# A change to a kernel

A Trainium2 kernel in Tile. Each change is traced through the code before it is run; then its result is given, and at the end why.

## The inputs

From the reference program:

~~~python
D_MODEL = 1024
BATCH = 1
SEQ = 256
DEPTH = 2
N_HEADS_ATTN = 8
HEAD_DIM = 64
N_KV_GROUPS = 2
HEADS_PER_GROUP = N_HEADS_ATTN // N_KV_GROUPS
D_ATTN = N_HEADS_ATTN * HEAD_DIM
D_KV = N_KV_GROUPS * HEAD_DIM
D_CONV = D_MODEL - D_ATTN
CONV_WIDTH = 3
CMP_BLOCK = 32
CMP_STRIDE = 16
CMP_OVERLAP = CMP_BLOCK // CMP_STRIDE
CMP_HIDDEN = 256
SEL_BLOCK = 64
SEL_RATIO = SEL_BLOCK // CMP_STRIDE
N_SELECT = 16
WINDOW = 512
Q_BLOCK = 128
ROPE_THETA = 500000.0
ROPE_DIM = HEAD_DIM // 4
D_FF = 2816
N_GATES = 3 * N_HEADS_ATTN
D_IN_PROJ = D_ATTN + 6 * D_KV + N_GATES + 3 * D_CONV
EPS = 1e-6
NEG_INF = -1e30
FORCE_SCORE = 1e9
MAX_POS_OFFSET = 1024
SCALE = 1.0 / math.sqrt(HEAD_DIM)
DEPTH_2 = 4
N_MIXERS = 3
ALPHA = (2.0 * DEPTH_2) ** 0.25
BETA = (8.0 * DEPTH_2) ** -0.25
LN_EPS = 1e-5
HEAD_NORM_EPS = 1e-6
HGRN_EXPAND = 128
HGRN_HEADS = D_MODEL // HGRN_EXPAND
HGRN_DK = HGRN_EXPAND
HGRN_DV = D_MODEL // HGRN_HEADS
HGRN_CHUNK = 64
MLSTM_HEADS = 8
MLSTM_CONV = 4
def setup_inputs(seed=0):
    out = dict(first_inputs(seed))
    for name, value in second_inputs(seed + 1).items():
        if name != "x":
            out[name + "_2"] = value
    return out
def setup_inputs(seed=0):
    import zlib
    import numpy as np
    out = dict(_drawn_inputs(seed))
    spreads = {}
    factors = {'cmp_pe_k': 8.0,
     'cmp_pe_v': 3.654,
     'hgrn_norm_w_2': 8.0,
     'hgrn_lb_logits_2': 8.0,
     'mlstm_norm_w_2': 8.0,
     's5_a_re_2': 64.0,
     's5_a_im_2': 55.808,
     's5_log_dt_2': 64.0,
     's5_b_re_2': 64.0,
     's5_b_im_2': 64.0,
     's5_c_re_2': 64.0,
     's5_c_im_2': 64.0}
    for name, (base, spread) in spreads.items():
        noise = np.random.default_rng([zlib.crc32(name.encode()), seed]).standard_normal(out[name].shape)
        drawn = base * np.exp(spread * noise) if base else spread * noise
        out[name] = __import__('jax').numpy.asarray(drawn.astype(out[name].dtype))
    for name, factor in factors.items():
        out[name] = (out[name] * factor).astype(out[name].dtype)
    return out
~~~

## The kernel

This version passes the check below. Parts that the changes do not touch are left out, as marked.

~~~python
import math
from contextlib import ExitStack
import numpy as np
import concourse.bass as bass
import concourse.tile as tile
from concourse import mybir
P = 128
F32 = mybir.dt.float32
F32R = mybir.dt.float32r
BF = mybir.dt.bfloat16
I32 = mybir.dt.int32
U8 = mybir.dt.uint8
AF = mybir.ActivationFunctionType
OP = mybir.AluOpType
AX = mybir.AxisListType
PSUM = bass.MemoryType.PSUM
D = 1024
S = 256
# ... lines 19 to 22 left out
EPS = 1e-6
# ... lines 24 to 26 left out
TS5 = 2
NJ = S // TS5
# ... lines 29 to 32 left out
def _constants():
# ... lines 34 to 47 left out
    r = np.arange(P)
    c["vcm"] = 0.5 * ((r // 15)[:, None] == np.arange(8)[None, :]) * (r < 120)[:, None]
    d = p % 64
    inv = 500000.0 ** (-(np.arange(8) * 2.0) / 16.0)
    c["freq"] = np.where(d < 16, inv[d % 8], 0.0)[:, None]
    rot = np.zeros((P, P))
    for m_ in range(P):
        if m_ % 64 < 8:
            rot[m_ + 8, m_] = -1.0
        elif m_ % 64 < 16:
            rot[m_ - 8, m_] = 1.0
    c["rot"] = rot
    c["bd"] = ((p // 16)[:, None] == (p // 16)[None, :]).astype(np.float64)
# ... lines 61 to 70 stand in the diff
_COFF, _n = {}, 0
for _k, _v in _CONST.items():
    _COFF[_k] = (_n, _v.shape[1])
    _n += _v.shape[1]
_CONST_ARR = np.concatenate([_CONST[k] for k in _CONST], axis=1).astype(np.float32)
def _ws(w):
    *b, k, n = w.shape
# ... lines 78 to 80 left out
def _xs(w):
    *b, k, n = w.shape
# ... lines 83 to 88 left out
def layout(inp):
    I = {k: np.asarray(v) for k, v in inp.items()}
# ... lines 91 to 118 left out
    cg = I["conv_out_norm"].reshape(2, 4, P).transpose(0, 2, 1)
# ... lines 120 to 143 left out
    gb = np.zeros((P, 2), np.float32)
# ... lines 145 to 149 left out
    o["s5_o"] = _xs(np.concatenate([w[:, a + i * 512:a + (i + 1) * 512] for i in range(2) for a in (0, D)], axis=-1))
    pp = lambda a: a[0].reshape(32, 2, 64).transpose(1, 2, 0).reshape(P, 32)
    ld = np.broadcast_to(I["s5_log_dt_2"][0].reshape(32, 2, 1), (32, 2, 64)).transpose(1, 2, 0).reshape(P, 32)
    dsk = I["s5_d_2"][0].reshape(8, P).T
    o["s5_s"] = np.ascontiguousarray(np.concatenate([pp(I["s5_a_re_2"]), pp(I["s5_a_im_2"]), ld, dsk], axis=1))
    bb = lambda a: a[0].reshape(32, 2, 64, 16).transpose(1, 2, 0, 3).reshape(P, 512)
    cc = lambda a: a[0].reshape(32, 2, 16, 64).transpose(1, 3, 0, 2).reshape(P, 512)
    o["s5_bc"] = np.ascontiguousarray(np.stack(
        [bb(I["s5_b_re_2"]), bb(I["s5_b_im_2"]), cc(I["s5_c_re_2"]), cc(I["s5_c_im_2"])], axis=0))
    return {k: np.ascontiguousarray(v) for k, v in o.items()}
TAG = {
    "bc": "bc", "xn": "nt", "tp": "nt", "tl": "nt", "yh": "nt", "hm": "nt", "junk": "jk",
    "silu": "f2", "hf": "f2", "hh": "fh", "hl": "fh",
# ... lines 163 to 175 stand in the diff
class Program:
    def __init__(self, tc, ctx, d, out):
        self.tc, self.d, self.out = tc, d, out
        self.nc = nc = tc.nc
# ... lines 180 to 185 stand in the diff
        for h in range(2):
            t = self.cst.tile([P, D], F32, name=f"x{h}")
            nc.sync.dma_start(t, d["x"][h * P:(h + 1) * P])
            self.x.append(t)
        c = self.cst.tile([P, _CONST_ARR.shape[1]], F32, name="consts")
        nc.scalar.dma_start(c, d["cst"])
        self.c = {k: c[:, o:o + n] for k, (o, n) in _COFF.items()}
        self.ident = self.c["ident"]
        self.identb = self.cst.tile([P, P], BF, name="identb")
        nc.vector.tensor_copy(self.identb, self.ident)
        self.mqb = self.cst.tile([P, P], BF, name="mqb")
# ... lines 197 to 199 left out
    def t(self, shape, name, dt=F32):
        tag = TAG[name]
        return self.ap.tile(shape, dt, name=name, tag=tag, bufs=RING[tag])
    def sm(self, n, dt=F32, p=P):
        return self.ap.tile([p, n], dt, name="sm", tag="sm", bufs=RING["sm"])
    def bank(self, tag="ba"):
        return self.ps.tile([P, 512], F32, name="bank", tag=tag, bufs=RING[tag])
    def raw(self, src):
        n = src.shape[-1]
        t = self.wp.tile([P, 1024], F32, name="raw", tag="raw", bufs=RING["raw"])
        self.nc.sync.dma_start(t[:, :n], src)
        return t[:, :n]
    def panel(self, src, a):
        nc = self.nc
        r = self.raw(src)
        n = src.shape[-1]
        hi = self.wp.tile([P, 1024], F32R, name="whi", tag="whi", bufs=RING["whi"])[:, :n]
        lo = self.wp.tile([P, 1024], F32R, name="wlo", tag="wlo", bufs=RING["wlo"])[:, :n]
        nc.scalar.activation(hi, r, AF.Copy)
        nc.vector.tensor_sub(lo, r, hi.bitcast(F32))
        return hi.rearrange("p (a b) -> p a b", a=a), lo.rearrange("p (a b) -> p a b", a=a)
    def mm3(self, out, lh, ll, rh, rl, start, stop):
        mm = self.nc.tensor.matmul
        mm(out, lh, rh, start=start, stop=False)
        mm(out, lh, rl, start=False, stop=False)
        mm(out, ll, rh, start=False, stop=stop)
    def gemm_ws(self, xT, srcs):
        b = self.bank("gb")
        for f in range(2):
            wh, wl = self.panel(srcs[f], 8)
            for k in range(8):
                self.mm3(b[:, f * S:f * S + S], wh[:, k], wl[:, k], xT[0][:, k, :], xT[1][:, k, :], k == 0, k == 7)
        return b
    def gemm_xs(self, xT, srcs, nk=2, n=512):
        bs = [self.bank("gb"), self.bank("gb")]
        last = srcs.shape[0] - 1
        for i in range(last + 1):
            src = srcs[i]
            wh, wl = self.panel(src, nk)
            for half in range(2):
                t = slice(half * P, half * P + P)
                for k in range(nk):
                    kk = i * nk + k
                    self.mm3(bs[half][:, :n], xT[0][:, kk, t], xT[1][:, kk, t], wh[:, k, :], wl[:, k, :],
                             kk == 0, i == last and k == nk - 1)
        return bs
    def bcast(self, vec, n, scale=None):
        t = self.t([P, n], "bc")
        self.nc.sync.dma_start(t, bass.AP(tensor=vec.tensor, offset=vec.offset, ap=[[0, P], [1, n]]))
# ... lines 249 to 255 left out
    def rstd(self, ss, scale, eps, n=1):
        t = self.sm(n)
        self.nc.vector.tensor_scalar(t, ss, scale, eps, op0=OP.mult, op1=OP.add)
# ... lines 259 to 262 left out
    def transpose_in(self, xn, xT, half, k0s=(0, 4)):
        nc = self.nc
        t = slice(half * P, half * P + P)
        for k0 in k0s:
# ... lines 267 to 281 left out
        xT = self.new_xT()
# ... lines 283 to 321 left out
        xT = self.new_xT()
# ... lines 323 to 327 left out
        acc, pend = [], None
# ... lines 329 to 358 left out
        xT = self.pre_rms(d[f + "_pre"][l])
        acc = self.ffn(xT, d[f + "_g"][l], d[f + "_u"][l], d[f + "_d"][l])
# ... lines 361 to 363 left out
        xT = self.plain_T()
        acc = self.ffn(xT, d["ffn3_g"][l], d["ffn3_u"][l], d["ffn3_d"][l])
        self.post_ln(acc, d["ln_g"][l, 1], d["ln_b"][l, 1])
    def scr(self, n, dt=F32):
        if self.scr_at + n > 512 or self.scr_tile is None:
            self.scr_tile, self.scr_at = self.t([P, 512], "scr"), 0
        t = self.scr_tile[:, self.scr_at:self.scr_at + n]
        self.scr_at += n
        return t if dt == F32 else t.bitcast(dt)
    def round_(self, x, scale, n):
        k = self.scr(n)
        self.nc.vector.tensor_scalar(k, x, scale, MAGIC, op0=OP.mult, op1=OP.add)
# ... lines 376 to 411 left out
    def rope_tables(self):
# ... lines 413 to 415 left out
        nc.scalar.dma_start(pi, bass.AP(tensor=pos.tensor, offset=pos.offset, ap=[[0, P], [1, S]]))
# ... lines 417 to 421 left out
        self.rs = self.cst.tile([P, S], F32, name="ropes")
        r, k = self.t([P, S], "angr"), self.t([P, S], "angk")
        self.sincos(ang, self.rc, self.rs, r, k)
    def rope(self, raw, out, n):
        nc = self.nc
        b = self.bank()
        bv = b.rearrange("p (a t) -> p a t", a=2)
        for i in range(n):
            nc.tensor.matmul(bv[:, i], self.c["rot"], raw[:, i], start=True, stop=True)
        t = self.t([P, 2, S], "rt")
        nc.vector.tensor_mul(t[:, :n], bv[:, :n], self.rs[:, None, :].to_broadcast([P, n, S]))
        nc.vector.tensor_mul(out, raw, self.rc[:, None, :].to_broadcast([P, n, S]))
        nc.vector.tensor_add(out, out, t[:, :n])
    def hybrid(self, l):
        nc, d, c = self.nc, self.d, self.c
        xT = self.pre_rms(d["mix_pre"][l])
        par = self.t([P, 436], "nsas")
        nc.sync.dma_start(par[:, :d["nsa_s"].shape[-1]], d["nsa_s"][l])
        w2k, w2v = par[:, 0:256], par[:, 256:384]
        pe = [par[:, 384:400], par[:, 400:416]]
        cw = par[:, 416:428].rearrange("p (w f) -> p w f", w=3)
# ... lines 443 to 475 stand in the diff
            for g in range(2):
                for r in range(2):
                    ps_ = slice(r * 64, r * 64 + 64)
                    if g == r:
                        base = kcv[ps_, kv, r:r + 1]
                    else:
                        base = sw[ps_, kv, 0:1]
                    src = bass.AP(tensor=base.tensor, offset=base.offset, ap=[list(base.ap[0]), [2, 16], [16, 15]])
                    nc.gpsimd.tensor_copy(X[ps_, :, g * 15:g * 15 + 15], src)
# ... lines 485 to 491 stand in the diff
                    nc.tensor.matmul(b[q:q + 32, :256], X[:, cg * 4 + jj], ws[cg][:, jj], start=jj == 0, stop=jj == 3,
                                     tile_position=(0, q))
            nc.vector.tensor_copy(part[:, kv], b[:, :256])
        b = self.bank()
        for kv in range(2):
            for ht in range(2):
                i = kv * 2 + ht
                nc.tensor.matmul(b[:, i * 30:i * 30 + 30], part[:, kv, ht * P:ht * P + P], c["sel"], start=True, stop=True)
        hv = b[:, :120]
        x2, th = self.t([P, 120], "gx2"), self.t([P, 120], "gth")
        nc.scalar.activation(x2, hv, AF.Square)
        nc.vector.tensor_scalar(x2, x2, 0.044715, 1.0, op0=OP.mult, op1=OP.add)
        nc.vector.tensor_mul(x2, x2, hv)
        nc.scalar.activation(th, x2, AF.Tanh, scale=math.sqrt(2.0 / math.pi))
        hid = self.t([P, 120], "hid")
        nc.vector.scalar_tensor_tensor(hid, th, 1.0, hv, op0=OP.add, op1=OP.mult)
        hidv = self.t([P, 2, 4, 30], "hidv")
        for ht in range(2):
            nc.vector.tensor_copy(hidv[:, ht], hid[:, 60 + ht * 30:90 + ht * 30][:, None, :].to_broadcast([P, 4, 30]))
        b = self.bank()
        for ht in range(2):
            nc.tensor.matmul(b[:, :30], w2k[:, ht * P:ht * P + P], hid[:, ht * 30:ht * 30 + 30], start=ht == 0, stop=ht == 1)
        kbd = self.sm(30)
        nc.vector.tensor_mul(kbd, b[:, :30], c["kcm"])
        b = self.bank()
        for ht in range(2):
            nc.tensor.matmul(b[:120, :64], hidv[:, ht].rearrange("p a n -> p (a n)"), w2v[:, ht * 64:ht * 64 + 64],
                             start=ht == 0, stop=ht == 1)
        vbd = self.t([P, 8, 64], "vbd")
# ... lines 521 to 526 stand in the diff
            ts = slice(half * P, half * P + P)
            nk = half + 1
            b = self.bank()
            for i in range(4):
                nc.tensor.matmul(b[:, i * 30:i * 30 + 30], qT[:, i, ts], kbd, start=True, stop=True)
            sc = self.t([P, 8, 15], "sc")
            bc15 = lambda t: t[:, half * 15:half * 15 + 15][:, None, :].to_broadcast([P, 8, 15])
            nc.vector.tensor_add(sc, b[:, :120].rearrange("p (a n) -> p a n", a=8), bc15(c["cneg"]))
            mx = self.sm(8)
            nc.vector.tensor_reduce(mx, sc, axis=AX.X, op=OP.max)
            nc.vector.tensor_sub(sc, sc, mx[:, :, None].to_broadcast([P, 8, 15]))
            nc.scalar.activation(sc, sc, AF.Exp)
# ... lines 539 to 547 left out
            pcT = self.t([P, P], "pcT")
            nc.scalar.activation(pcT[:120], b[:120, :P], AF.Copy)
            PT = [self.t([P, 2, 4, P], "PT") for _ in range(2 * nk)]
            kw = nk * P
            for i in range(4):
                bks = [self.bank(), self.bank()]
                for g in range(2):
                    gs = slice(g * 64, g * 64 + 64)
                    bv = bks[g][:, :2 * kw].rearrange("p (a k) -> p a k", a=2)
                    nc.tensor.matmul(bv, qr[gs, i, ts], kr[gs, :, :kw], start=True, stop=False)
                for g in range(2):
                    bv = bks[g][:, :2 * kw].rearrange("p (a k) -> p a k", a=2)
                    nc.tensor.matmul(bv[:, :, kw - P:kw], self.identb, self.mqb[:, None, :].to_broadcast([P, 2, P]),
                                     start=False, stop=True)
                nm, den = self.sm(4), self.sm(4)
                Ps = []
                for g in range(2):
                    bv = bks[g][:, :2 * kw].rearrange("p (a k) -> p a k", a=2)
# ... lines 566 to 575 left out
                for br in range(2):
                    b = self.bank()
                    for kb in range(nk):
                        for g in range(2):
                            if br == 0 and kb == 0:
# ... lines 581 to 583 left out
                            nc.tensor.transpose(b[:, (kb * 2 + g) * P:(kb * 2 + g + 1) * P], Ps[g][:, br, kb * P:kb * P + P], self.ident)
                    for kb in range(nk):
                        src = b[:, kb * 256:kb * 256 + 256].rearrange("p (g t) -> p g t", g=2)
                        dst = PT[br * nk + kb][:, :, i]
                        if br == 0:
                            nc.scalar.activation(dst, src, AF.Copy)
# ... lines 590 to 599 stand in the diff
            for i in range(4):
                nc.tensor.matmul(ob[:, i * P:i * P + P], vbdf[:120, i * P:i * P + P], pcT[:120], start=False, stop=i == 3)
            sq = self.t([P, 512], "sqa")
            nc.scalar.activation(sq, ob, AF.Square)
            y = self.t([P, 4, P], "ya")
            nc.vector.tensor_mul(y, ob.rearrange("p (i t) -> p i t", i=4), again[:, :, None].to_broadcast([P, 4, P]))
            nc.scalar.activation(aT[0][:, :, ts], y, AF.Copy)
            nc.vector.tensor_sub(aT[1][:, :, ts], y, aT[0][:, :, ts].bitcast(F32))
            b = self.bank()
            for i in range(4):
                nc.tensor.matmul(b[:, 0:1], sq[:, i * P:i * P + P], c["ones"], start=i == 0, stop=i == 3)
            ss = self.sm(1)
# ... lines 612 to 615 left out
        for j in range(2):
# ... lines 617 to 631 left out
            yf = y.rearrange("p a t -> p (a t)")
            nc.vector.tensor_mul(yf, b3, yf)
            sq = self.t([P, 2, S], "sqc")
# ... lines 635 to 642 left out
        for half in range(2):
# ... lines 644 to 650 left out
        for n in range(2):
            ns = slice(n * 512, n * 512 + 512)
            bc = self.gemm_xs(cT, d["nsa_o"][l, n, 2:4])
# ... lines 654 to 665 left out
    def out_proj(self, yT, src):
        bs = [self.gemm_xs(yT, src[n]) for n in range(2)]
        return [[bs[0][h], bs[1][h]] for h in range(2)]
    def hgrn(self, j, i):
        nc, d, c = self.nc, self.d, self.c
        xT = self.plain_T()
        lb = oml = None
        if i > 0:
            lg = self.sm(32)
            nc.sync.dma_start(lg, d["hg_lb"])
            lv = lg.rearrange("p (h a) -> p h a", h=8)
# ... lines 677 to 695 left out
        nc.sync.dma_start(nw, bass.AP(tensor=nsrc.tensor, offset=nsrc.offset, ap=[[0, P], [1, P]]))
        att = {}
        for bt in range(2):
# ... lines 699 to 701 left out
            qt = self.t([P, 4, S], "hqt")
            fl = lambda t, u: t[:, 2 * u:2 * u + 2].rearrange("p a t -> p (a t)")
            for u in range(2):
                b = self.gemm_ws(xT, d["hg_a"][j, bt * 8 + 4 * u:bt * 8 + 4 * u + 2])
                nc.scalar.activation(fl(a, u), b, AF.Sigmoid)
                nc.scalar.activation(fl(k, u), b, AF.Sigmoid, scale=-1.0)
                if lb is not None:
                    for w in range(2):
                        h = bt * 4 + 2 * u + w
                        nc.vector.tensor_scalar(a[:, 2 * u + w], a[:, 2 * u + w], oml[:, h:h + 1], lb[:, h:h + 1], op0=OP.mult, op1=OP.add)
                        nc.vector.tensor_scalar(k[:, 2 * u + w], k[:, 2 * u + w], oml[:, h:h + 1], None, op0=OP.mult)
                b = self.gemm_ws(xT, d["hg_a"][j, bt * 8 + 4 * u + 2:bt * 8 + 4 * u + 4])
                nc.scalar.activation(fl(q, u), b, AF.Sigmoid)
# ... lines 715 to 734 stand in the diff
                kv = k.rearrange("p h (n b l) -> p (h n) b l", b=2, l=L)
                T2 = None
                if lv_ < 6:
                    T2 = self.t([P, nb], "hT")
                    nc.vector.tensor_mul(T2, Tv[:, :, 0], Tv[:, :, 1])
                nc.vector.tensor_mul(qv[:, :, 1], qv[:, :, 1], Tv[:, :, 0:1].to_broadcast([P, nb, L]))
                nc.vector.tensor_mul(kv[:, :, 0], kv[:, :, 0], Tv[:, :, 1:2].to_broadcast([P, nb, L]))
                T = T2
            b = self.bank()
            for h in range(4):
                nc.tensor.matmul(b[:, h * P:h * P + P], k[:, h, 0:P], qt[:, h, P:S], start=True, stop=True)
            X = self.t([P, 4, P], "attx")
# ... lines 747 to 749 left out
        gs = [self.t([P, D], "hg") for _ in range(2)]
        for n in range(4):
            bs = self.gemm_xs(xT, d["hg_v"][j, n])
# ... lines 753 to 762 left out
        yT = self.new_xT()
        for half in range(2):
            ob = []
            ss = self.sm(8)
            for bt in range(2):
# ... lines 768 to 778 left out
                sq = self.t([P, 4, P], "hsq")
# ... lines 780 to 784 left out
    def mlstm(self, i):
        nc, d, c = self.nc, self.d, self.c
        xT = self.plain_T()
        par = self.t([P, 436], "mls")
# ... lines 789 to 791 left out
        wh, wl = self.panel(d["ml_t"], 8)
# ... lines 793 to 799 left out
        e, z, w, acc = [self.t([8, S], "lg") for _ in range(4)]
        nc.scalar.activation(e, f, AF.Abs)
        nc.scalar.activation(e, e, AF.Exp, scale=-1.0)
# ... lines 803 to 809 left out
        nc.vector.scalar_tensor_tensor(acc, acc, 1.0, z, op0=OP.add, op1=OP.mult)
# ... lines 811 to 813 left out
        one = acc
        nc.vector.memset(one, 1.0)
        nc.vector.tensor_tensor_scan(B, one, f, 0.0, op0=OP.mult, op1=OP.add)
        nc.vector.tensor_sub(a, li, B)
        nc.vector.tensor_tensor_scan(M, one, a, 0.0, op0=OP.mult, op1=OP.max)
        nM, nm = li, f
# ... lines 820 to 822 left out
        for half in range(2):
# ... lines 824 to 827 left out
        bv = b[:, :32].rearrange("p (h a e) -> p h a e", h=2, a=2)
        nc.vector.tensor_copy(an.rearrange("p (h e) -> p h e", h=2), bv[:, :, 0])
        nc.scalar.activation(emt.rearrange("p (h e) -> p h e", h=2), bv[:, :, 1], AF.Exp)
        att = []
# ... lines 832 to 865 left out
        gs = [self.t([P, D], "mg") for _ in range(2)]
        for half in range(2):
# ... lines 868 to 878 left out
        yT = self.new_xT()
        for half in range(2):
            ob, banks = [], []
            den, ss = self.sm(8), self.sm(8)
            for h0 in (0, 3, 6):
# ... lines 884 to 895 left out
                sq = self.t([P, 3, P], "msq")
# ... lines 897 to 904 left out
            rs = self.rstd(ss, 1.0 / P, EPS, 8)
# ... lines 906 to 908 left out
    def cmul(self, orr, oi, ar, ai, br, bi, t):
        v = self.nc.vector
        v.tensor_mul(orr, ar, br)
        v.tensor_mul(t, ai, bi)
        v.tensor_sub(orr, orr, t)
        v.tensor_mul(oi, ar, bi)
        v.tensor_mul(t, ai, br)
        v.tensor_add(oi, oi, t)
    def s5_params(self):
        nc, d = self.nc, self.d
        v = nc.vector
        T = TS5
        par = self.cst.tile([P, 104], F32, name="s5par")
        nc.scalar.dma_start(par, d["s5_s"])
        self.s5d = par[:, 96:104]
# ... lines 924 to 929 left out
        keep = self.cst.tile([P, 2 * T + 1, 2, 32], F32, name="s5keep")
# ... lines 931 to 938 left out
        pr, pi_ = cs, sn
        for m in range(2, T + 1):
            nr, ni = (keep[:, 0, 0], keep[:, 0, 1]) if m == T else (self.scr(32), self.scr(32))
            self.cmul(nr, ni, pr, pi_, cs, sn, t)
            pr, pi_ = nr, ni
# ... lines 944 to 958 left out
        nr = self.scr(32)
        v.tensor_scalar(nr, ab[1][0], -1.0, None, op0=OP.add)
        cr, ci = keep[:, T + 1, 0], keep[:, T + 1, 1]
        v.tensor_mul(cr, nr, are)
        v.tensor_mul(t, ab[1][1], aim)
        v.tensor_add(cr, cr, t)
        v.tensor_mul(cr, cr, den)
        v.tensor_mul(ci, ab[1][1], are)
        v.tensor_mul(t, nr, aim)
        v.tensor_sub(ci, ci, t)
        v.tensor_mul(ci, ci, den)
# ... lines 970 to 1056 stand in the diff
            v.tensor_mul(t_, Z[1], E[1])
            v.tensor_add(W[0], W[0], t_)
            v.tensor_mul(W[1], Z[1], E[0])
            v.tensor_mul(t_, Z[0], E[1])
            v.tensor_sub(W[1], W[1], t_)
            mg = self.t([P, 8, NJ], "s5mg")
            nc.scalar.activation(mg, self.s5mag[:, prs][:, :, None].to_broadcast([P, 8, NJ]), AF.Copy)
            nc.gpsimd.memset(mg[:, :, 0:1], 0.0)
            for ri in range(2):
# ... lines 1066 to 1093 stand in the diff
                nc.vector.tensor_mul(g, za[half], g)
                hs[half].append(g)
        self.post_ln(hs, d["ln_g"][i, 0], d["ln_b"][i, 0])
# ... lines 1097 to 1110 stand in the diff
            stages = []
            for l in range(2):
                stages += [("ffn1", l), ("mix", l), ("ffn2", l)]
            for i in range(4):
                stages += [(("hgrn", "mlstm", "s5")[i % 3], i), ("ffn3", i)]
        names = [s[0] for s in stages]
# ... lines 1117 to 1122 stand in the diff
                self.hybrid(s[1])
            elif s[0] == "hgrn":
                self.hgrn(s[1] // 3, s[1])
            elif s[0] == "mlstm":
                self.mlstm(s[1])
            elif s[0] == "s5":
                self.s5(s[1])
# ... lines 1130 to 1133 left out
def build(tc, d, out, stages=None):
# ... lines 1135 to 1147 left out
~~~

## The check

Each version is built for the chip and then run in the instruction-level simulator with its race detector on. The run must end, and the outputs must be finite and agree with the reference within bounds. A version can fail by a data race, a semaphore race, a deadlock, NaN or inf, wrong values, a read of memory that it has not written, or a refusal by the build. The simulator fills memory that was never written with NaN and refuses most reads of bytes that still belong to an earlier tile. Tile gives a tile its slot at its first write; tiles of one tag take their slots in the order in which the code first writes them, while other ready work may be reordered; a deadlock over slots is found when the kernel is built.

## Change 1, to the kernel above

~~~diff
--- before.py
+++ after.py
@@ -61,10 +61,11 @@
     c["ones"] = np.ones((P, 1))
     c["mhalf"] = np.full((P, 8), -0.5)
     c["hpi"] = np.full((P, 1), math.pi / 2)
-    lv = np.zeros((P, 7, P))
-    for i in range(7):
+    s, t_ = (p % 32)[:, None], np.arange(32)[None, :]
+    c["id32"] = (s == t_).astype(np.float64)
+    lv = np.zeros((P, 5, 32))
+    for i in range(5):
         L = 1 << i
-        s, t_ = p[:, None], p[None, :]
         lv[:, i] = (s // (2 * L) == t_ // (2 * L)) & (s % (2 * L) < L) & (t_ % (2 * L) >= L)
     return c, lv.reshape(P, -1).astype(np.float32)
 _CONST, _LEVELS = _constants()
@@ -163,13 +164,13 @@
     "posi": "m2", "posf": "m2", "ang": "m2", "angr": "m2", "angk": "m2", "scr": "m2", "rt": "f2", "lvlf": "m4",
     "nsas": "par", "qT": "m4", "qrot": "m4", "kcv": "m2", "kcvsw": "m2", "kraw": "m2", "krot": "m2", "vn": "vn",
     "part": "m2", "cmpx": "m2", "gx2": "s1", "gth": "s1", "hid": "s1", "hidv": "vn", "vbd": "m2",
-    "ahi": "m4", "alo": "m4", "sc": "s1", "pcT": "s1", "PT": "m4", "prob": "fh", "sqa": "sq", "ya": "sq",
+    "w1": "m4", "ahi": "m4", "alo": "m4", "sc": "s1", "pcT": "s1", "PT": "m4", "prob": "fh", "sqa": "sq", "ya": "sq",
     "chi": "m4", "clo": "m4", "cgs": "f2", "cu": "f2", "cy": "f2", "sqc": "sqc",
-    "ha": "m4", "hk": "m4", "hq": "m4", "hqt": "m4", "att": "m2", "hT": "f2", "attx": "m2", "hv": "m4", "hg": "m4", "hsq": "sq",
+    "ha": "m4", "hk": "m4", "hq": "m4", "hqt": "m4", "att": "fh", "att32": "vn", "hT": "f2", "attx": "m2", "hv": "m4", "hg": "m4", "hsq": "sq",
     "mls": "par", "li": "vn", "lf": "vn", "lg": "m2", "mu": "f2", "my": "f2", "dm": "fh", "matt": "m2", "mv": "m4", "mg": "m4",
     "msq": "sq",
-    "s5u": "fh", "s5bc": "m2", "s5wB": "m4", "s5kb": "m2", "s5cb": "m2", "s5t": "s1", "s5bbd": "f2", "s5E": "m4", "s5et": "sq",
-    "s5Z": "m4", "s5W": "m4", "s5tmp": "m4", "s5mg": "m4", "s5y": "f2", "s5g": "f2",
+    "s5u": "m2", "s5u2": "fh", "s5bc": "m2", "s5wB": "m4", "s5kd": "m2", "s5cb": "m4", "s5t": "s1", "s5bbd": "m4", "s5bb0": "m2", "s5E": "m4",
+    "s5et": "sq", "s5Z": "m4", "s5W": "m4", "s5tmp": "nt", "s5mg": "nt", "s5y": "vn", "s5g": "f2",
 }
 RING = {"bc": 2, "nt": 2, "jk": 1, "m4": 12, "f2": 4, "fh": 4, "m2": 8, "sq": 2, "sqc": 2, "vn": 3, "s1": 8, "par": 1, "sm": 24,
         "raw": 4, "whi": 5, "wlo": 5, "gb": 3, "ba": 3, "bb": 2}
@@ -180,6 +181,7 @@
         self.cst = ctx.enter_context(tc.tile_pool(name="cst", bufs=1))
         self.wp = ctx.enter_context(tc.tile_pool(name="wp", bufs=1))
         self.ap = ctx.enter_context(tc.tile_pool(name="act", bufs=1))
+        self.dp = ctx.enter_context(tc.tile_pool(name="dram", bufs=1, space=bass.MemoryType.DRAM))
         self.ps = ctx.enter_context(tc.tile_pool(name="ps", bufs=8, space=PSUM))
         self.x = []
         self.scr_tile, self.scr_at = None, 0
@@ -443,33 +445,16 @@
         par2 = self.sm(8)
         nc.sync.dma_start(par2, d["nsa_s"][l, :, 428:436])
         cgain, again = par2[:, 0:4], par2[:, 4:8]
-        qT = self.t([P, 4, S], "qT")
-        qr = self.t([P, 4, S], "qrot")
+        w1 = [[self.t([P, 1024], "w1") for _ in range(4)] for _ in range(2)]
+        for kv in range(2):
+            for cg in range(4):
+                nc.scalar.dma_start(w1[kv][cg], d["nsa_w1"][l, kv, cg])
         b = self.gemm_ws(xT, d["nsa_a"][l, 6:8])
         kcv = self.t([P, 2, S], "kcv")
         nc.scalar.activation(kcv.rearrange("p a t -> p (a t)"), b, AF.Copy)
         sw = self.t([P, 2, S], "kcvsw")
         nc.scalar.dma_start(sw[64:128, :, 0:S - 1], kcv[0:64, :, 1:S])
         nc.scalar.dma_start(sw[0:64], kcv[64:128])
-        for i in range(2):
-            b = self.gemm_ws(xT, d["nsa_a"][l, 2 * i:2 * i + 2])
-            nc.scalar.activation(qT[:, 2 * i:2 * i + 2].rearrange("p a t -> p (a t)"), b, AF.Copy, scale=0.125)
-            self.rope(qT[:, 2 * i:2 * i + 2], qr[:, 2 * i:2 * i + 2], 2)
-        b = self.gemm_ws(xT, d["nsa_a"][l, 4:6])
-        kr_raw = self.t([P, 2, S], "kraw")
-        nc.scalar.activation(kr_raw.rearrange("p a t -> p (a t)"), b, AF.Copy)
-        kr = self.t([P, 2, S], "krot")
-        self.rope(kr_raw, kr, 2)
-        bs = self.gemm_xs(xT, d["nsa_v"][l], n=280)
-        vn, gates = [], []
-        for h in range(2):
-            v = self.t([P, 256], "vn")
-            nc.scalar.activation(v, bs[h][:, :256], AF.Copy)
-            vn.append(v)
-            g = self.sm(24)
-            nc.scalar.activation(g, bs[h][:, 256:280], AF.Tanh, scale=0.5)
-            nc.vector.tensor_scalar(g, g, 0.5, 0.5, op0=OP.mult, op1=OP.add)
-            gates.append(g)
         part = self.t([P, 2, 256], "part")
         for kv in range(2):
             X = self.t([P, 16, 32], "cmpx")
@@ -485,7 +470,7 @@
             nc.gpsimd.tensor_copy(X[:, :, 30], pe[kv])
             nc.gpsimd.memset(X[:, :, 31], 0.0)
             b = self.bank()
-            ws = [self.raw(d["nsa_w1"][l, kv, cg]).rearrange("p (j n) -> p j n", j=4) for cg in range(4)]
+            ws = [w.rearrange("p (j n) -> p j n", j=4) for w in w1[kv]]
             for jj in range(4):
                 for cg in range(4):
                     q = cg * 32
@@ -521,6 +506,27 @@
         nc.vector.tensor_mul(vbd[:120], b[:120, None, :64].to_broadcast([120, 8, 64]),
                              c["vcm"][:120, :, None].to_broadcast([120, 8, 64]))
         vbdf = vbd.rearrange("p a b -> p (a b)")
+        qT = self.t([P, 4, S], "qT")
+        qr = self.t([P, 4, S], "qrot")
+        for i in range(2):
+            b = self.gemm_ws(xT, d["nsa_a"][l, 2 * i:2 * i + 2])
+            nc.scalar.activation(qT[:, 2 * i:2 * i + 2].rearrange("p a t -> p (a t)"), b, AF.Copy, scale=0.125)
+            self.rope(qT[:, 2 * i:2 * i + 2], qr[:, 2 * i:2 * i + 2], 2)
+        b = self.gemm_ws(xT, d["nsa_a"][l, 4:6])
+        kr_raw = self.t([P, 2, S], "kraw")
+        nc.scalar.activation(kr_raw.rearrange("p a t -> p (a t)"), b, AF.Copy)
+        kr = self.t([P, 2, S], "krot")
+        self.rope(kr_raw, kr, 2)
+        bs = self.gemm_xs(xT, d["nsa_v"][l], n=280)
+        vn, gates = [], []
+        for h in range(2):
+            v = self.t([P, 256], "vn")
+            nc.scalar.activation(v, bs[h][:, :256], AF.Copy)
+            vn.append(v)
+            g = self.sm(24)
+            nc.scalar.activation(g, bs[h][:, 256:280], AF.Tanh, scale=0.5)
+            nc.vector.tensor_scalar(g, g, 0.5, 0.5, op0=OP.mult, op1=OP.add)
+            gates.append(g)
         aT = (self.t([P, 4, S], "ahi", F32R), self.t([P, 4, S], "alo", F32R))
         rss = []
         for half in range(2):
@@ -590,10 +596,10 @@
                         else:
                             nc.vector.tensor_copy(dst, src)
             ob = self.bank()
-            for g in range(2):
-                gs = slice(g * 64, g * 64 + 64)
-                for br in range(2):
-                    for kb in range(nk):
+            for br in range(2):
+                for kb in range(nk):
+                    for g in range(2):
+                        gs = slice(g * 64, g * 64 + 64)
                         nc.tensor.matmul(ob[gs], vn[kb][:, br * P + g * 64:br * P + g * 64 + 64],
                                          PT[br * nk + kb][:, g].rearrange("p i t -> p (i t)"),
                                          start=br == 0 and kb == 0, stop=False, tile_position=(0, g * 64))
@@ -715,20 +721,43 @@
                 nc.vector.tensor_mul(fl(q, u), b, fl(q, u))
                 nc.vector.tensor_mul(fl(qt, u), fl(q, u), fl(a, u))
             A = [self.t([P, 4, P], "att") for _ in range(2)]
-            def level(lhs, rhs, half):
+            for half in range(2):
+                nc.gpsimd.memset(A[half], 0.0)
+            a32 = self.t([P, 8, 32], "att32")
+            def small(lhs, rhs):
                 b = self.bank()
-                t = slice(half * P, half * P + P)
-                for h in range(4):
-                    nc.tensor.matmul(b[:, h * P:h * P + P], lhs[:, h, t], rhs[:, h, t], start=True, stop=True)
-                return b.rearrange("p (h t) -> p h t", h=4)
-            for half in range(2):
-                nc.vector.tensor_mul(A[half], level(k, q, half), self.ident[:, None, :].to_broadcast([P, 4, P]))
+                for half in range(2):
+                    for h in range(4):
+                        for blk in range(4):
+                            t = slice(half * P + blk * 32, half * P + blk * 32 + 32)
+                            c0 = (half * 4 + h) * 32
+                            nc.tensor.matmul(b[blk * 32:blk * 32 + 32, c0:c0 + 32], lhs[:, h, t], rhs[:, h, t],
+                                             start=True, stop=True, tile_position=(0, blk * 32))
+                return b[:, :256].rearrange("p (a t) -> p a t", a=8)
+            nc.vector.tensor_mul(a32, small(k, q), c["id32"][:, None, :].to_broadcast([P, 8, 32]))
             T = a.rearrange("p h t -> p (h t)")
             for lv_ in range(7):
                 L = 1 << lv_
-                for half in range(2):
-                    m = self.lvl[:, lv_ * P:lv_ * P + P][:, None, :].to_broadcast([P, 4, P])
-                    nc.vector.copy_predicated(A[half], m, level(k, qt, half))
+                if L < 32:
+                    m = self.lvl[:, lv_ * 32:lv_ * 32 + 32][:, None, :].to_broadcast([P, 8, 32])
+                    nc.vector.copy_predicated(a32, m, small(k, qt))
+                else:
+                    b = self.bank()
+                    bv = b[:, :8 * L].rearrange("p (g h t) -> p g h t", g=2, h=4)
+                    for half in range(2):
+                        for h in range(4):
+                            for s0 in range(0, P, 2 * L):
+                                o = half * P + s0
+                                nc.tensor.matmul(bv[s0:s0 + L, half, h], k[:, h, o:o + L], qt[:, h, o + L:o + 2 * L],
+                                                 start=True, stop=True, tile_position=(0, s0))
+                    for s0 in range(0, P, 2 * L):
+                        for half in range(2):
+                            nc.scalar.activation(A[half][s0:s0 + L, :, s0 + L:s0 + 2 * L], bv[s0:s0 + L, half], AF.Copy)
+                if L == 16:
+                    for blk in range(4):
+                        bs_ = slice(blk * 32, blk * 32 + 32)
+                        for half in range(2):
+                            nc.scalar.activation(A[half][bs_, :, bs_], a32[bs_, half * 4:half * 4 + 4], AF.Copy)
                 nb = 4 * S // (2 * L)
                 Tv = T.rearrange("p (n b) -> p n b", b=2)
                 qv = qt.rearrange("p h (n b l) -> p (h n) b l", b=2, l=L)
@@ -970,87 +999,119 @@
         for m in range(2, T + 1):
             self.cmul(keep[:, T + m, 0], keep[:, T + m, 1], keep[:, T + m - 1, 0], keep[:, T + m - 1, 1], *ab[1], t)
         self.s5k = keep
+    def s5_prep(self, q):
+        nc, d, c = self.nc, self.d, self.c
+        v = nc.vector
+        keep, dr = self.s5k, self.s5dram
+        prs = slice(q * 8, q * 8 + 8)
+        bc = self.t([P, 4, 8, 16], "s5bc")
+        nc.gpsimd.dma_start(bc, d["s5_bc"][:, :, q * P:q * P + P].rearrange("a p n -> p a n"))
+        br, bi, cr, ci = [bc[:, a] for a in range(4)]
+        coef = lambda m, ri: keep[:, m, ri, prs][:, :, None].to_broadcast([P, 8, 16])
+        tmp = [self.t([P, 8, 16], "s5t") for _ in range(3)]
+        def expand(dst, src, neg=False):
+            for g in range(2):
+                gs = slice(g * 64, g * 64 + 64)
+                nc.scalar.activation(dst[gs, :, g * 16:g * 16 + 16], src[gs], AF.Copy, scale=-1.0 if neg else 1.0)
+        cb = self.t([P, 2, 2, 8, 32], "s5cb")
+        nc.gpsimd.memset(cb, 0.0)
+        expand(cb[:, 1, 0], cr)
+        expand(cb[:, 1, 1], ci, True)
+        self.cmul(tmp[0], tmp[1], cr, ci, coef(1, 0), coef(1, 1), tmp[2])
+        expand(cb[:, 0, 0], tmp[0])
+        expand(cb[:, 0, 1], tmp[1], True)
+        bbd = self.t([P, 2, 8, 2, 32], "s5bbd")
+        nc.gpsimd.memset(bbd, 0.0)
+        bb0 = self.t([P, 2, 8, 32], "s5bb0")
+        nc.gpsimd.memset(bb0, 0.0)
+        for tau in range(2):
+            m = TS5 + 2 - tau
+            self.cmul(tmp[0], tmp[1], br, bi, coef(m, 0), coef(m, 1), tmp[2])
+            for ri in range(2):
+                expand(bbd[:, ri, :, tau], tmp[ri])
+                if tau == 1:
+                    expand(bb0[:, ri], tmp[ri])
+        wB = self.t([P, 4, 2, P], "s5wB")
+        for pp in range(4):
+            b = self.bank()
+            for ri in range(2):
+                nc.tensor.transpose(b[:, ri * P:ri * P + P], bbd[:, ri, 2 * pp:2 * pp + 2].rearrange("p n t c -> p (n t c)"), self.ident)
+            nc.scalar.activation(wB[:, pp].rearrange("p r n -> p (r n)"), b[:, :256], AF.Copy)
+        kd = self.t([P, 2, 2, P], "s5kd")
+        for tt in range(2):
+            b = self.bank()
+            for ri in range(2):
+                nc.tensor.matmul(b[:, :P], bb0[:, ri, tt * 4:tt * 4 + 4].rearrange("p n c -> p (n c)"),
+                                 cb[:, 1, ri, tt * 4:tt * 4 + 4].rearrange("p n c -> p (n c)"),
+                                 start=ri == 0, stop=ri == 1)
+            v.tensor_scalar(kd[:, 1, tt], self.ident, self.s5d[:, q * 2 + tt:q * 2 + tt + 1], None, op0=OP.mult)
+            v.tensor_mul(kd[:, 0, tt], b[:, :P], c["bd"])
+            v.tensor_add(kd[:, 0, tt], kd[:, 0, tt], kd[:, 1, tt])
+        E = [self.t([P, 8, NJ], "s5E") for _ in range(2)]
+        v.memset(E[0][:, :, 0:1], 1.0)
+        v.memset(E[1][:, :, 0:1], 0.0)
+        ph = (keep[:, 0, 0, prs], keep[:, 0, 1, prs])
+        et = self.t([P, 8, NJ // 2], "s5et")
+        n = 1
+        while n < NJ:
+            if n > 1:
+                nx = (self.scr(8), self.scr(8))
+                self.cmul(*nx, *ph, *ph, self.scr(8))
+                ph = nx
+            pr, pi_ = [z[:, :, None].to_broadcast([P, 8, n]) for z in ph]
+            self.cmul(E[0][:, :, n:2 * n], E[1][:, :, n:2 * n], E[0][:, :, 0:n], E[1][:, :, 0:n], pr, pi_, et[:, :, :n])
+            n *= 2
+        for k, t in enumerate([E[0], E[1], wB, cb]):
+            nm = "abcd"[:len(t.shape) - 1]
+            nc.gpsimd.dma_start(dr[q][:, k * 1024:k * 1024 + 1024], t.rearrange(f"p {' '.join(nm)} -> p ({' '.join(nm)})"))
+        nc.gpsimd.dma_start(dr[q][:, 4096:4608], kd.rearrange("p a b n -> p (a b n)"))
     def s5(self, i):
         nc, d, c = self.nc, self.d, self.c
         v = nc.vector
-        T = TS5
         xT = self.plain_T()
-        keep = self.s5k
-        uT = [self.t([P, 2, T, NJ], "s5u") for _ in range(4)]
+        dr = self.s5dram
+        us, u2s = [], []
         for q in range(4):
             b = self.gemm_ws(xT, d["s5_u"][2 * q:2 * q + 2])
-            nc.scalar.activation(uT[q], b.rearrange("p (a j t) -> p a t j", a=2, t=T), AF.Copy)
+            bv = b.rearrange("p (a j t) -> p a t j", a=2, t=2)
+            u2 = self.t([P, 2, 2, NJ], "s5u2")
+            for r in range(4):
+                for tau in range(2):
+                    o = (r % 2) * 64 + tau * 32
+                    nc.scalar.activation(u2[o:o + 32, :, r // 2], bv[r * 32:r * 32 + 32, :, tau], AF.Copy)
+            u = self.t([P, 2, 2, NJ], "s5u")
+            nc.scalar.activation(u, bv, AF.Copy)
+            us.append(u)
+            u2s.append(u2)
         yT = self.new_xT()
+        acc = []
+        def out_part(n, bs, k0, k1):
+            for kp in range(k0, k1):
+                wh, wl = self.panel(d["s5_o"][n, kp], 2)
+                for half in range(2):
+                    t = slice(half * P, half * P + P)
+                    for k in range(2):
+                        kk = kp * 2 + k
+                        self.mm3(bs[half], yT[0][:, kk, t], yT[1][:, kk, t], wh[:, k, :], wl[:, k, :], kk == 0, kk == 7)
         for q in range(4):
             prs = slice(q * 8, q * 8 + 8)
-            bc = self.t([P, 4, 8, 16], "s5bc")
-            nc.sync.dma_start(bc, d["s5_bc"][:, :, q * P:q * P + P].rearrange("a p n -> p a n"))
-            bcv = lambda m, ri: keep[:, m, ri, prs][:, :, None].to_broadcast([P, 8, 16])
-            wB = self.t([P, T, 2, 2, P], "s5wB")
-            kb = self.t([P, T, 2, P], "s5kb")
-            cb = [self.t([P, 2, 8, 32], "s5cb") for _ in range(T + 1)]
-            tmp = [self.t([P, 8, 16], "s5t") for _ in range(3)]
-            br, bi, cr, ci = [bc[:, a] for a in range(4)]
-            def expand(dst, src, neg=False):
-                dv = dst.rearrange("p n (g c) -> p n g c", g=2)
-                for g in range(2):
-                    gs = slice(g * 64, g * 64 + 64)
-                    nc.scalar.activation(dv[gs, :, g], src[gs], AF.Copy, scale=-1.0 if neg else 1.0)
-            for m in range(T + 1):
-                nc.gpsimd.memset(cb[m], 0.0)
-            expand(cb[0][:, 0], cr)
-            expand(cb[0][:, 1], ci, True)
-            for m in range(1, T + 1):
-                self.cmul(tmp[0], tmp[1], cr, ci, bcv(m, 0), bcv(m, 1), tmp[2])
-                expand(cb[m][:, 0], tmp[0])
-                expand(cb[m][:, 1], tmp[1], True)
-            for m in range(T):
-                self.cmul(tmp[0], tmp[1], br, bi, bcv(T + 1 + m, 0), bcv(T + 1 + m, 1), tmp[2])
-                bbd = self.t([P, 2, 8, 32], "s5bbd")
-                nc.gpsimd.memset(bbd, 0.0)
-                expand(bbd[:, 0], tmp[0])
-                expand(bbd[:, 1], tmp[1])
-                for tt in range(2):
-                    ts = slice(tt * 4, tt * 4 + 4)
+            ld = [self.t([P, 1024], nm) for nm in ("s5E", "s5E", "s5wB", "s5cb")]
+            for k, t in enumerate(ld):
+                nc.sync.dma_start(t, dr[q][:, k * 1024:k * 1024 + 1024])
+            kd = self.t([P, 2, 2, P], "s5kd")
+            nc.sync.dma_start(kd.rearrange("p a b n -> p (a b n)"), dr[q][:, 4096:4608])
+            E = [t.rearrange("p (n j) -> p n j", n=8) for t in ld[:2]]
+            wB = ld[2].rearrange("p (n r m) -> p n r m", n=4, r=2)
+            cb = ld[3].rearrange("p (t r n m) -> p t r n m", t=2, r=2, n=8)
+            Z = [self.t([P, 8, NJ], "s5Z") for _ in range(2)]
+            for tt in range(2):
+                for ri in range(2):
                     b = self.bank()
-                    for ri in range(2):
-                        nc.tensor.transpose(b[:, ri * P:ri * P + P], bbd[:, ri, ts].rearrange("p n c -> p (n c)"), self.ident)
-                    nc.scalar.activation(wB[:, m, :, tt], b[:, :256].rearrange("p (r n) -> p r n", r=2), AF.Copy)
-                    b = self.bank()
-                    for ri in range(2):
-                        nc.tensor.matmul(b[:, :P], bbd[:, ri, ts].rearrange("p n c -> p (n c)"),
-                                         cb[0][:, ri, ts].rearrange("p n c -> p (n c)"), start=ri == 0, stop=ri == 1)
-                    nc.vector.tensor_mul(kb[:, m, tt], b[:, :P], c["bd"])
-                    if m == 0:
-                        tile_ = q * 2 + tt
-                        nc.vector.scalar_tensor_tensor(kb[:, m, tt], self.ident, self.s5d[:, tile_:tile_ + 1], kb[:, m, tt],
-                                                       op0=OP.mult, op1=OP.add)
-            E = [self.t([P, 8, NJ], "s5E") for _ in range(2)]
-            nc.vector.memset(E[0][:, :, 0:1], 1.0)
-            nc.vector.memset(E[1][:, :, 0:1], 0.0)
-            ph = [(keep[:, 0, 0, prs], keep[:, 0, 1, prs])]
-            n = 1
-            et = self.t([P, 8, NJ // 2], "s5et")
-            while n < NJ:
-                if len(ph) > 1 or n > 1:
-                    a_, b_, t_ = self.sm(8), self.sm(8), self.sm(8)
-                    self.cmul(a_, b_, *ph[-1], *ph[-1], t_)
-                    ph.append((a_, b_))
-                pr, pi_ = [z[:, :, None].to_broadcast([P, 8, n]) for z in ph[-1]]
-                self.cmul(E[0][:, :, n:2 * n], E[1][:, :, n:2 * n], E[0][:, :, 0:n], E[1][:, :, 0:n], pr, pi_, et[:, :, :n])
-                n *= 2
-            Z = [self.t([P, 8, NJ], "s5Z") for _ in range(2)]
-            for r in range(4):
-                rs = slice(r * 32, r * 32 + 32)
-                b = self.bank()
-                bv = b[:, :4 * NJ].rearrange("p (a t j) -> p a t j", a=2, t=2)
-                for tt in range(2):
-                    for ri in range(2):
-                        for tau in range(T):
-                            nc.tensor.matmul(bv[:, ri, tt], wB[rs, T - 1 - tau, ri, tt], uT[q][rs, tt, tau], start=tau == 0, stop=tau == T - 1,
-                                             tile_position=(r * 32, 0))
-                for ri in range(2):
-                    nc.scalar.activation(Z[ri].rearrange("p (t r) j -> p t r j", t=2)[:, :, r], bv[:, ri], AF.Copy)
+                    for r in range(4):
+                        rs = slice((r % 2) * 64, (r % 2) * 64 + 64)
+                        nc.tensor.matmul(b[:, r * NJ:r * NJ + NJ], wB[rs, tt * 2 + r // 2, ri], u2s[q][rs, tt, r // 2],
+                                         start=True, stop=True)
+                    nc.scalar.activation(Z[ri][:, tt * 4:tt * 4 + 4].rearrange("p n j -> p (n j)"), b, AF.Copy)
             W = [self.t([P, 8, NJ], "s5W") for _ in range(2)]
             t_ = self.t([P, 8, NJ], "s5tmp")
             v.tensor_mul(W[0], Z[0], E[0])
@@ -1066,28 +1127,39 @@
                 v.tensor_tensor_scan(Z[ri].rearrange("p n j -> p (n j)"), mg.rearrange("p n j -> p (n j)"),
                                      W[ri].rearrange("p n j -> p (n j)"), 0.0, op0=OP.mult, op1=OP.add)
             self.cmul(W[0], W[1], Z[0], Z[1], E[0], E[1], t_)
+            if q == 3:
+                acc = [[self.bank("gb"), self.bank("gb")], [self.bank("gb"), self.bank()]]
+                for n in range(2):
+                    out_part(n, acc[n], 0, 3)
             for tt in range(2):
-                b = self.bank()
+                b = self.bank("bb")
                 y = b[:, :S]
-                for m in range(T):
-                    nc.tensor.matmul(y[:, m * NJ:], kb[:, m, tt], uT[q][:, tt, 0:T - m].rearrange("p t j -> p (t j)"),
-                                     start=m == 0, stop=False)
-                for r in range(4):
-                    rs = slice(r * 32, r * 32 + 32)
-                    for tau in range(T):
-                        for ri in range(2):
-                            nc.tensor.matmul(y[rs, tau * NJ + 1:(tau + 1) * NJ], cb[tau + 1][:, ri, tt * 4 + r],
-                                             W[ri][:, tt * 4 + r, 0:NJ - 1], start=False, stop=tau == T - 1 and ri == 1,
-                                             tile_position=(0, r * 32))
+                nc.tensor.matmul(y[:, :NJ], kd[:, 0, tt], us[q][:, tt, 0], start=True, stop=False)
+                nc.tensor.matmul(y[:, NJ:], kd[:, 1, tt], us[q][:, tt, 1], start=False, stop=False)
+                for ri in range(2):
+                    for r in range(4):
+                        rs = slice(r * 32, r * 32 + 32)
+                        nc.tensor.matmul(y[rs, 1:NJ], cb[:, 0, ri, tt * 4 + r], W[ri][:, tt * 4 + r, 0:NJ - 1],
+                                         start=False, stop=False, tile_position=(0, r * 32))
+                for ri in range(2):
+                    for r in range(4):
+                        rs = slice(r * 32, r * 32 + 32)
+                        nc.tensor.matmul(y[rs, NJ:], cb[:, 1, ri, tt * 4 + r], W[ri][:, tt * 4 + r],
+                                         start=False, stop=ri == 1, tile_position=(0, r * 32))
                 yf = self.t([P, S], "s5y")
-                nc.scalar.activation(yf.rearrange("p (j t) -> p t j", t=T), y.rearrange("p (t j) -> p t j", t=T), AF.Gelu_apprx_tanh)
+                nc.scalar.activation(yf.rearrange("p (j t) -> p t j", t=2), y.rearrange("p (t j) -> p t j", t=2), AF.Gelu_apprx_tanh)
                 k = q * 2 + tt
                 nc.scalar.activation(yT[0][:, k], yf, AF.Copy)
                 nc.vector.tensor_sub(yT[1][:, k], yf, yT[0][:, k].bitcast(F32))
         hs = [[], []]
         for n in range(2):
-            za = self.gemm_xs(yT, d["s5_o"][2 * n])
-            zb = self.gemm_xs(yT, d["s5_o"][2 * n + 1])
+            if n == 0:
+                za, zb = acc
+                for m in range(2):
+                    out_part(m, acc[m], 3, 4)
+            else:
+                za = self.gemm_xs(yT, d["s5_o"][2])
+                zb = self.gemm_xs(yT, d["s5_o"][3])
             for half in range(2):
                 g = self.t([P, 512], "s5g")
                 nc.scalar.activation(g, zb[half], AF.Sigmoid)
@@ -1097,14 +1169,15 @@
     def tables(self, names):
         nc = self.nc
         if "hgrn" in names:
-            self.lvl = self.cst.tile([P, 7 * P], U8, name="lvl")
-            lf = self.t([P, 7 * P], "lvlf")
+            self.lvl = self.cst.tile([P, 160], U8, name="lvl")
+            lf = self.t([P, 160], "lvlf")
             nc.scalar.dma_start(lf, self.d["lvl"])
             nc.gpsimd.tensor_copy(self.lvl, lf)
         if "mix" in names:
             self.rope_tables()
         if "s5" in names:
             self.s5_params()
+            self.s5dram = [self.dp.tile([P, 4608], F32, name=f"s5dram{q}") for q in range(4)]
     def run(self, stages=None):
         nc = self.nc
         if stages is None:
@@ -1117,6 +1190,9 @@
         for n, s in enumerate(stages):
             if n == (1 if len(stages) > 1 else 0):
                 self.tables(names)
+            if "s5" in names:
+                for q in ([n - 3] if 3 <= n < 7 and len(stages) > 1 else range(4) if len(stages) == 1 else []):
+                    self.s5_prep(q)
             if s[0] in ("ffn1", "ffn2"):
                 self.ffn_first(*s)
             elif s[0] == "mix":
~~~

### Trace

1. The hunks in order.
- Constants: adds `id32`; the level masks shrink to 5×32.
- TAG: `w1`→m4, `att`→fh, `att32`→vn, `s5u`→m2, `s5u2`→fh, `s5cb` and `s5bbd`→m4, `s5tmp` and `s5mg`→nt, `s5y`→vn. RING is unchanged.
- A DRAM pool `dp` is added.
- hybrid: eight `w1` tiles are preloaded; the q, k and v projections move after `vbd`; `ws` now views `w1`; the `ob` loop puts g innermost.
- hgrn: 32-wide `small`, direct blocks for L=32 and L=64, copies into `A`.
- New `s5_prep`, which spills to `s5dram`. `s5` gets `u2`, reloads, new Z matmuls, four `acc` banks (gb×3, ba×1) and y on tag `bb`.
- tables and run: `lvl` is 160 wide; prep q runs at stages n=3..6.

2. hybrid rings. Does m4 (12 slots) overflow? `w1` takes 8. Its last readers are the `part` matmuls, which come before `qT` in the code and need only m2 tiles and a ba bank. Later qT, qr, aT×2, PT×(2+4), chi and clo make 12 tiles, which fit.
On vn (3 slots): `hidv` is now first, then `vn[0]` and `vn[1]`, 3 in all.
`qT`, `qr`, `kr`, `vn` and `gates` are first read in the half loop, after their new place.

3. `ob` order. `start=br == 0 and kb == 0` now fires for g=0 and then g=1. These write partitions 0–63 and 64–127, which are different quadrants, so neither start clears the other's bits. Both are column tiles on the same rows.

4. hgrn.
- `small`: every matmul contracts over all 128 partitions with start=True. Outputs are `b[blk*32:+32, c0:c0+32]`, with c0 up to 224. All of `b[:, :256]` is written before it is read, and nothing accumulates.
- Masks: s=p%32 is the key and t the query inside the block, matching `lhs[:,h,t]` as rows.
- L=32: s0=0 and 64; `bv` is 256 columns. Only rows s0..s0+31 are written, and only those are read.
- L=64: s0=0, 512 columns, rows 0–63.
- The copy at `L == 16` follows the last `copy_predicated`. The remaining blocks of `A` come from the memset to 0.
- `att` on fh: 2 tiles × 2 batches = 4 = RING. Whether `xT` also uses fh depends on `new_xT`, which is left out.

5. s5_prep indices. keep[1] and keep[2] are filled in lines left out. From the old use `bcv(m)`, they hold a and a². keep[3] = coef and keep[4] = coef·a.
tau=0 gives m=4 and tau=1 gives m=3, matching the old `wB[T-1-tau]`.
The transpose input `bbd[:, ri, 2pp:2pp+2]` is 2·2·32 = 128 columns ordered (n t c). So wB row = n·64 + tau·32 + c.
DRAM columns 0–4607 are all written: four blocks of 1024 plus 512. The reload uses the same ranges of a pool tile, which Tile orders. `self.tables` runs at n=1, before prep at n=3.
m4 use in prep: cb, bbd, wB, E×2.

6. Output algebra. y0 = (K0+D)u0 + C·a·s_{j-1}, from `kd[:,0]` and `cb[:,0]` on `W[..., 0:NJ-1]`. y1 = D·u1 + C·s_j, from `kd[:,1]` and `cb[:,1]` on the whole W. Here s_j already holds a·B·u0 + B·u1, so the sum agrees with the old form.
In the y bank, the first matmul clears the bits on all four quadrants. The second, `y[:, NJ:]` with start=False, finds them clear and overwrites. The later ones add.

7. `u2`. Row o=(r%2)·64+tau·32 and index r//2 receive `bv[r*32:+32, :, tau]`. This matches wB row n·64+tau·32+c for pair tt·4+r = 2·(tt·2+r//2)+r%2. All four row groups are written for both indices.
The ScalarE copies shift partitions, for example r=0, tau=1 goes from 0 to 32. The Trainium skill does not say whether that is refused. Both starts are multiples of 32.
fh holds 4 `u2` tiles.

8. Slots at q=3. `acc` takes gb×3 and one ba bank. y uses bb. `out_part(.., 0, 3)` reads yT columns kk=0..5, written for q=0..2. kk=6,7 come after, with stop at kk==7. In n=1, `za` gets two of the three gb slots of `acc`, as the sigmoid and the muls release them. `zb[0]` gets the third. `zb[1]` is a fourth gb tile and needs a slot held by the new `za` or by `zb[0]`.
`za[0]` is freed by the mul for half 0, which needs `sigmoid(zb[0])`, which needs `zb[0]` complete. In `gemm_xs` the halves interleave per panel. The first write of `zb[1]` (panel 0) waits for that slot while `zb[0]` finishes panels 1–3 on another tile. Panel 0 stays live meanwhile, so 4 panels are needed, and whi/wlo hold 5. No cycle forms, provided the scheduler moves those matmuls ahead, which it may do for ready work.
On m2 the live tiles are us×4 plus kd, within 8. On nt they are `t_` and `mg`, which is 2.

9. Z matmuls. One bank `b` per (tt, ri) is shared by `for r in range(4)`, with `rs = slice((r % 2) * 64, ...)`:
- r=0: rows 0–63 → columns 0–127
- r=1: rows 64–127 → columns 128–255
- r=2: rows 0–63 → columns 256–383
- r=3: rows 64–127 → columns 384–511

All four write 128 output partitions of the same bank. The Trainium skill, page "TensorE: Matmul & The Clock Gate", states that the tile's row comes from the partition where lhsT and rhs start. So r=0 and r=1 are different row tiles, even without `tile_position`.
Is anything ordering them? They write disjoint columns, and as two TensorE instructions they get queue order only. The Trainium skill, page "PSUM — Partial Sum Buffer", states that different row tiles cannot access one bank at once, and that two such writes of one tiling mode into one bank × quadrant raise the collision error.
The removed code took `b = self.bank()` inside `for r`, one bank per row tile. That guard is gone, and no manual dependency is printed. This is a PSUM bank conflict at q=0, tt=0, ri=0.

10. Weighing. Steps 2–7 close on printed lines, apart from the omitted `new_xT` and the partition-shifted copy. Step 8 leaves a possible slot deadlock that depends on reordering, but the count of panels leaves room. Step 9 holds on every schedule: adjacent matmuls from row tiles 0 and 64 write one bank with no wait between them. The expected first failure is that PSUM bank conflict in `s5`.

Verdict before the run: it fails with a data race (chance of passing: 14 in 100).

### Result

The version failed with a data race.

~~~text
PsumBankConflict: PSUM bank conflict (core 0): PE WRITE(bank_18460) and the earlier PE WRITE(bank_18460) both use PSUM bank 1, partitions 0-31, and nothing orders them: the earlier instruction is PE instruction #11725 and engine PE is only synchronized with PE instructions through #11605. PSUM collision: two Tensor Engine matmuls from different row tiles (stationary operands at SBUF partitions 0 and 64, tiling mode 64x128) write the same PSUM bank quadrant (partitions 0-127 and 0-127) without ordering. The PE array runs different row tiles of one tiling mode concurrently; on trn2 this is NRT error 1004 (PSUM_COLLISION) at 4 or more fp32 columns per matmul and silently wrong sums at 1-2 columns.
Prior Instruction I-18461 :  PE Matmult wait:S[DMAHW6_49]>=1040 out=[dt.float32@bank_18460_set:[[512, 128], [1, 128]]] in=[dt.float32@s5u2_18219_set:[[512, 64], [1, 128]], dt.float32@s5wB_18450_set:[[1024, 64], [1, 128]]] start_tensor_calc=True stop_tensor_calc=True tile_size=(64, 128) tile_position=(0, 0) 
Current Instruction I-18462 :  PE Matmult out=[dt.float32@bank_18460_set+128:[[512, 128], [1, 128]]] in=[dt.float32@s5u2_18219_set+32768:[[512, 64], [1, 128]], dt.float32@s5wB_18450_set+65536:[[1024, 64], [1, 128]]] start_tensor_calc=True stop_tensor_calc=True tile_size=(64, 128) tile_position=(64, 0) 
~~~

## Trying a fix

Step 9 of the trace already found this. In the message I-18461 and I-18462 are its r=0 and r=1 matmuls: row tiles 0 and 64, mode 64x128, columns from 0 and from 128 of bank_18460. The repair gives each row tile its own bank.

~~~diff
--- before.py
+++ after.py
@@ -1105,12 +1105,13 @@
             cb = ld[3].rearrange("p (t r n m) -> p t r n m", t=2, r=2, n=8)
             Z = [self.t([P, 8, NJ], "s5Z") for _ in range(2)]
-            for tt in range(2):
-                for ri in range(2):
+            for ri in range(2):
+                for r in range(2):
+                    rs = slice(r * 64, r * 64 + 64)
                     b = self.bank()
-                    for r in range(4):
-                        rs = slice((r % 2) * 64, (r % 2) * 64 + 64)
-                        nc.tensor.matmul(b[:, r * NJ:r * NJ + NJ], wB[rs, tt * 2 + r // 2, ri], u2s[q][rs, tt, r // 2],
+                    for pp in range(4):
+                        nc.tensor.matmul(b[:, pp * NJ:pp * NJ + NJ], wB[rs, pp, ri], u2s[q][rs, pp // 2, pp % 2],
                                          start=True, stop=True)
-                    nc.scalar.activation(Z[ri][:, tt * 4:tt * 4 + 4].rearrange("p n j -> p (n j)"), b, AF.Copy)
+                    nc.scalar.activation(Z[ri].rearrange("p (a r) j -> p a r j", r=2)[:, :, r],
+                                         b.rearrange("p (a j) -> p a j", a=4), AF.Copy)
             W = [self.t([P, 8, NJ], "s5W") for _ in range(2)]
             t_ = self.t([P, 8, NJ], "s5tmp")
~~~

Each bank now takes four matmuls of one row tile, pairs pp=0..3 in 4 × 128 = 512 columns, and the copy puts pair pp at state 2·pp+r as before. The count stays at four `ba` banks per q, each filled once and copied once. The altered order could still upset slots near `acc` at q=3, and wrong values may have been hidden behind this stop. The algebra recounts correctly, so a pass is likely. Chance of passing: 84 in 100.

The patched version passed the check.

The pass confirms that one bank per row tile clears the stop, and that values, slots and left-out lines hold in the check; the patched version was not run on a chip. The patch cures the fault and keeps the 64-row tiling and four Z banks per q. It gives up the contiguous copy: each bank now spans both tt, and its copy writes every second state. By the same rule, two half-filled banks per (tt, ri), one for each row tile, would also keep the row tiles apart (not run).

## Why change 1 failed

The rule is from the Trainium skill, page "PSUM — Partial Sum Buffer": different row tiles must not access one PSUM bank at the same time, and software has to keep them apart. Before the change `b = self.bank()` stood inside `for r`, so each row tile wrote a bank of its own.

A chip would be harmed too: at 128 fp32 columns per matmul, that page gives error 1004 when the writes overlap (not run).

The trace in hindsight. The trace's forecast was right, and step 9 decided it.

Step 6 holds: `kd[:, 0]` carries K0+D, `kd[:, 1]` carries D alone, and the sum agrees with the old form. Step 8's counts recount correctly (gb 3, whi/wlo 5, four panels). Step 2 is false in one remark: `qT` is first read by `self.rope` inside the moved block, not in the half loop. `qr` and `kr` are likewise read there by the `tensor_add` of `rope`, and the tiles of `gates` by their own `tensor_scalar`. The order is safe all the same, since those reads moved with the writes. Step 10 overstates that steps 2–7 close on printed lines apart from two points, since step 5 also used left-out lines.

Step 4 rested on the left-out `new_xT`, step 5 on left-out lines filling keep[1] and keep[2], and step 8 on a guess about reordering. The patched version keeps all those lines, so the fourth gb tile does not deadlock, the fh ring suffices and the build accepts the partition-shifted copies of step 7.

To carry over. When a change packs several matmuls into one PSUM bank, list the start partition of each matmul's operands. If they differ within one tiling mode and the outputs share a quadrant, disjoint columns give no protection, even with no `tile_position` written. Then give each row tile its own bank, or make sure that a wait orders the matmuls; queue order alone is not enough.
